# A change to a kernel

A Trainium2 kernel in raw Bass. Each change is traced through the code before it is run; then its result is given, and at the end why.

## The inputs

From the reference program:

~~~python
D_MODEL = 1024
BATCH = 1
SEQ = 1024
DEPTH = 1
M_WIDTH = D_MODEL // 2
M_HEADS = 4
M_HEAD_DIM = M_WIDTH // M_HEADS
M_CHUNK = 64
M_CONV = 4
N_WIDTH = D_MODEL - M_WIDTH
N_HEADS = 8
N_KV_GROUPS = 2
N_HEAD_DIM = N_WIDTH // N_HEADS
KV_WIDTH = N_KV_GROUPS * N_HEAD_DIM
CMP_BLOCK = 32
CMP_STRIDE = 16
CMP_HIDDEN = 2 * N_HEAD_DIM
SLC_BLOCK = 64
SLC_TOPK = 16
WINDOW = 512
NSA_Q_BLOCK = 32
ROPE_THETA = 10000.0
MOE_GROUPS = 4
EXPERTS_PER_GROUP = 8
N_EXPERTS = MOE_GROUPS * EXPERTS_PER_GROUP
TOP_K_IN_GROUP = 2
EXPERT_FF = D_MODEL // 2
MOE_ROW_BLOCK = 128
RMS_EPS = 1e-6
IN_WIDTHS = (M_WIDTH, M_WIDTH, M_WIDTH, M_WIDTH, M_HEADS, M_HEADS, N_WIDTH, KV_WIDTH, KV_WIDTH, KV_WIDTH, KV_WIDTH, KV_WIDTH, KV_WIDTH, 3 * N_HEADS)
IN_WIDTH = sum(IN_WIDTHS)
kernel_name = 'hybrid_mlstm_nsa_hmoe_block'
~~~

The reference program's inputs, by name, type and shape:

~~~text
x: float32 [1, 1024, 1024]
c: float32 [1, 1024]
positions: int32 [1, 1024]
ada_w: float32 [1, 1024, 6144]
ada_b: float32 [1, 6144]
norm_mix_pre: float32 [1, 1024]
norm_mix_post: float32 [1, 1024]
norm_ffn_pre: float32 [1, 1024]
norm_ffn_post: float32 [1, 1024]
w_in: float32 [1, 1024, 3360]
mlstm_conv_w: float32 [1, 4, 1024]
mlstm_gate_b: float32 [1, 8]
mlstm_head_norm: float32 [1, 512]
cmp_pe_k: float32 [1, 32, 64]
cmp_w1_k: float32 [1, 2048, 128]
cmp_w2_k: float32 [1, 128, 64]
cmp_pe_v: float32 [1, 32, 64]
cmp_w1_v: float32 [1, 2048, 128]
cmp_w2_v: float32 [1, 128, 64]
w_out: float32 [1, 1024, 1024]
router_grp_w: float32 [1, 1024, 4]
router_grp_b: float32 [1, 4]
router_exp_w: float32 [1, 1024, 32]
router_exp_b: float32 [1, 32]
expert_w1: float32 [1, 32, 1024, 512]
expert_w3: float32 [1, 32, 1024, 512]
expert_w2: float32 [1, 32, 512, 1024]
~~~

## The kernel

This version passes the check below. Parts that the changes do not touch are left out, as marked.

~~~python
from contextlib import ExitStack
import numpy as np
import concourse.bass as bass
from concourse import mybir
F32 = mybir.dt.float32
I32 = mybir.dt.int32
BF16 = mybir.dt.bfloat16
ALU = mybir.AluOpType
ACT = mybir.ActivationFunctionType
AX = mybir.AxisListType
P = 128
S = D = 1024
NT = S // P
KT = D // P
CH = S // 512
HD = 64
NH = 8
MH = 4
MW = 512
NEG = -1e30
EPS = 1e-6
NCMP = 63
NE = 32
NOV = 15
FF = 512
# ... lines 26 to 29 left out
MKT = 12294
# ... lines 31 to 33 left out
QT = RING0 + 8192
KSL, KWN, KCT = QT + 4096, QT + 5120, QT + 6144
VV = QT + 8224
MQT = VV + 2048
YM = MQT + 4096
# ... lines 39 to 41 left out
MH_SCALE = float(np.float32(P ** -0.5))
# ... lines 43 to 67 left out
        before = [("xT2", t - 1, 0), ("xT2", t - 1, 1)] if t else []
# ... lines 69 to 95 left out
def build(nc, d, out):
    JOB = job_list()
    ITEMS = ring_items(d)
    with ExitStack() as ctx:
        def sem(name):
            return ctx.enter_context(nc.semaphore(name))
        arena = ctx.enter_context(nc.sbuf_tensor("arena", [P, WORDS], F32))
        ps = ctx.enter_context(nc.psum_tensor("ps", [P, 8, 512], F32))
        def view(at, *shape, parts=P):
            n = int(np.prod(shape))
            v = arena[0:parts, at:at + n]
            if len(shape) == 2:
                v = v.rearrange("p (a b) -> p a b", b=shape[1])
            if len(shape) == 3:
                v = v.rearrange("p (a b c) -> p a b c", b=shape[1], c=shape[2])
            return v
        small = [SMALL]
        def tiny(*shape, parts=P, dt=F32):
            at = small[0]
            small[0] += int(np.prod(shape))
            assert small[0] <= WORDS
            v = view(at, *shape, parts=parts)
            return v if dt is F32 else v.bitcast(dt)
# ... lines 119 to 124 left out
        qT = view(QT, 4, S)
        kslT, kwnT = view(KSL, S), view(KWN, S)
        pairs_kv = [view(KCT + 1040 * a, 1040) for a in range(2)]
        vv = view(VV, NT, 4 * HD)
        yn, ym = view(MQT, NT, MW), view(YM, NT, MW)
# ... lines 130 to 145 left out
        wts, kw = [temp(MH, P) for _ in range(2)], [temp(MH, P) for _ in range(2)]
        num, inter = [temp(MH, P + 1) for _ in range(2)], [temp(MH, P + 1) for _ in range(2)]
        state = [temp(MH, P + 1) for _ in range(2)]
        junk_h = temp(MH, P)
# ... lines 150 to 157 stand in the diff
        mod = tiny(48)
        scale1, shift1, scale2, shift2 = (tiny(KT) for _ in range(4))
        sc_col = tiny(KT)
        ones = tiny(1)
        ada_sum = [view(at_, 4, 512) for at_ in (CONV, YM + 2048, CONV)]
        sum_sq, rstd = tiny(NT), tiny(NT)
        gate_b = tiny(8)
# ... lines 165 to 181 stand in the diff
        hop5 = tiny(8, 2, parts=4)
        gm32 = tiny(1, parts=32)
        vec = view(V1 + 2048, P, parts=124)
        hid = temp(2, 2, 64)
        pos_i, pos_f, ang, turns = view(MKT, S).bitcast(I32), view(MKT + S, S), view(MKT + 2 * S, S), view(MKT + 3 * S, S)
# ... lines 187 to 208 left out
        hbias_ready = sem("hbias_ready")
        decay_in, decay_masked, decay_exp = sem("decay_in"), sem("decay_masked"), sem("decay_exp")
# ... lines 211 to 222 stand in the diff
        xt = [view(E0 + D * i, D) for i in range(2)]
        yT = [view(E0 + D * (2 + i), KT, P) for i in range(2)]
# ... lines 225 to 255 left out
        hots, before, prefix, rank = route(NT, NE), route(NT, NE), route(NT, NE), route(NT, NE)
# ... lines 257 to 262 left out
        w13 = [[view(W + 4096 * n, KT, FF) for n in range(2)] for W in (W0, W1)]
        w2s = [view(W + 8192, 4, D) for W in (W0, W1)]
# ... lines 265 to 275 left out
        y2 = [view(W0 + D * (NG + i), D) for i in range(NG)]
        junk_g = view(W0 + 2 * NG * D, D)
# ... lines 278 to 285 stand in the diff
        x_sq, x_ms, x_sqrt, xn2_done = sem("x_sq"), sem("x_ms"), sem("x_sqrt"), sem("xn2_done")
        xn_stored = [sem(f"xn_stored{i}") for i in range(2)]
        exp_args, exps_done, hots_ready, slots_hot = sem("exp_args"), sem("exps_done"), sem("hots_ready"), sem("slots_hot")
        w13_in = [[sem(f"w{2 * n + 1}_in{i}") for n in range(2)] for i in range(2)]
        w2_in = [sem(f"w2_in{i}") for i in range(2)]
# ... lines 291 to 299 left out
        idx_seen, store_seen = sem("idx_seen"), sem("store_seen")
# ... lines 301 to 360 stand in the diff
            j = JOB[name]
            if j >= 8:
                eng.wait_ge(bank_read[j % 8], j // 8)
            return bank(name)
        def ready(eng, name):
            eng.wait_ge(psum_ready, JOB[name] + 1)
            return bank(name)
        def read(ins, name):
            ins.then_inc(bank_read[JOB[name] % 8], 1)
        def was_read(eng, name):
            eng.wait_ge(bank_read[JOB[name] % 8], JOB[name] // 8 + 1)
# ... lines 372 to 375 left out
        def end_stage(eng, k):
            eng.drain().then_inc(stage_end[k], 1)
            eng.wait_ge(stage_end[k], 4)
        def chain(eng, step):
            count = [0]
            def link(ins):
                count[0] += 1
                ins.then_inc(step, 1)
                eng.wait_ge(step, count[0])
# ... lines 385 to 390 left out
        def _(sp):
            rows = [(0, "ada_b"), (48, "norm_mix_pre"), (56, "norm_mix_post"), (64, "norm_ffn_pre"),
                    (72, "norm_ffn_post"), (80, "c"), (88, "mlstm_head_norm")]
            for at_row, name in rows:
                src = d[name].rearrange("(r p) -> r p", p=P)
                sp.dma_start(vec[at_row:at_row + src.shape[0], :], src).then_inc(vec_in, 16)
            sp.dma_start(vec[92:124, :], d["mlstm_conv_w"].rearrange("j (r p) -> (j r) p", p=P)).then_inc(vec_in, 16)
            def load_ring(i):
# ... lines 399 to 402 left out
                for col, part, src in ITEMS[i]:
# ... lines 404 to 406 left out
                    with nc.allow_non_contiguous_dma(reason="gate weights are 8 and 24 columns"):
                        sp.dma_start(dst[:, :, col:col + src.shape[2]], src).then_inc(ring_in[i % 3], 16)
# ... lines 409 to 412 left out
            with nc.allow_non_contiguous_dma(reason="small gate weights and columns, once"):
                for a, n in enumerate("kv"):
                    src = d["cmp_pe_" + n].rearrange("(j o) d -> o d j", o=2)
                    for o in range(2):
                        sp.dma_start(pairs_kv[a][o * HD:(o + 1) * HD, S:S + 16], src[o]).then_inc(const_in, 16)
            sp.dma_start(w2c[:, 0, :], d["cmp_w2_k"]).then_inc(const_in, 16)
            sp.dma_start(w2c[:, 1, :], d["cmp_w2_v"]).then_inc(const_in, 16)
            sp.dma_start(gate_b, d["mlstm_gate_b"].broadcast_to([P, 8])).then_inc(const_in, 16)
            sp.dma_start(freq, d["rope_cols"]).then_inc(const_in, 16)
            sp.dma_start(pos_i, d["positions"].broadcast_to([P, S])).then_inc(const_in, 16)
# ... lines 423 to 425 left out
            sp.dma_start(bc, d_nmx.rearrange("r l -> (r l)").rearrange("(a n) -> a n", a=1).broadcast_to([P, 32 * P])
                         .rearrange("p (h c l) -> p h c l", h=MH, c=NT)).then_inc(decay_in, 16)
            sp.dma_start(a_old, d_old.rearrange("r a -> a r").broadcast_to([P, 32])).then_inc(decay_in, 16)
# ... lines 429 to 437 stand in the diff
            sp.dma_start(b_router[:, 0:4], d["router_grp_b"].broadcast_to([P, 4])).then_inc(router_in, 16)
            sp.dma_start(b_router[:, 4:36], d["router_exp_b"].broadcast_to([P, NE])).then_inc(router_in, 16)
            sp.wait_ge(pool_e, 1)
            for b in range(NE, NB):
                sp.dma_start(d_y[b * P:(b + 1) * P, :].rearrange("p (a n) -> p a n", a=4),
                             zero_row.unsqueeze(1).broadcast_to([P, 4, 256])).then_inc(y_zeroed, 16)
# ... lines 444 to 449 stand in the diff
                    sp.dma_start(xt[t % 2], d["x"][(t + 2) * P:(t + 3) * P, :]).then_inc(xt_in[t % 2], 16)
                sp.wait_ge(xn2_done, t + 1)
                sp.dma_start(d_xn[t * P:(t + 1) * P, :], xn2[t % 2]).then_inc(xn_stored[t % 2], 16)
            sp.dma_start(w13[1][0], d["expert_w1"][1].rearrange("(k p) n -> p k n", p=P)).then_inc(w13_in[1][0], 16)
# ... lines 454 to 456 left out
            sp.dma_start(w13[1][1], d["expert_w3"][1].rearrange("(k p) n -> p k n", p=P)).then_inc(w13_in[1][1], 16)
            sp.wait_ge(stage_end["E"], 4)
            sp.wait_ge(xg_in[0], 16)
            sp.dma_start(w2s[1], d["expert_w2"][1].rearrange("(k p) n -> p k n", p=P)).then_inc(w2_in[1], 16)
            def load_weights(i, s):
                e = sp.value_load(block_tab[0:1, bass.ds(2 * i + s, 1)], min_val=0, max_val=NE - 1)
                sp.wait_ge(up_part[s], 2 * i + 1)
                for n, name in enumerate(("expert_w1", "expert_w3")):
                    sp.dma_start(w13[s][n], d[name][bass.ds(e, 1)].rearrange("a (k p) n -> p (a k) n", p=P))\
                      .then_inc(w13_in[s][n], 16)
                sp.wait_ge(down_done[s], i + 1)
                sp.dma_start(w2s[s], d["expert_w2"][bass.ds(e, 1)].rearrange("a (k p) n -> p (a k) n", p=P))\
                  .then_inc(w2_in[s], 16)
# ... lines 470 to 481 left out
        def _(pool):
            link = chain(pool, pool_step)
            link(nc.gpsimd.memset(ident, 0.0))
# ... lines 485 to 496 stand in the diff
            pool.wait_ge(psum_ready, JOB["ada03"] + 1)
            nc.gpsimd.memset(conv_raw[:, :, 0:3], 0.0).then_inc(pool_const, 1)
            pool.wait_ge(hop_out, 1)
            with nc.allow_non_contiguous_dma(reason="64 values each"):
# ... lines 501 to 515 left out
            pool.wait_ge(decay_in, 32)
# ... lines 517 to 522 stand in the diff
            link(nc.gpsimd.affine_select(out=upper, in_=ones_sq, compare_op=ALU.is_gt, fill=0.0, base=0,
                                         pattern=[[1, P]], channel_multiplier=-1))
            for v_, n_, b_ in ((iota32, NE, 0), (iota8, 8, 0), (iota4, 4, 0), (iota8m, 8, -64), (iota4m, 4, -64),
                               (iota15, NOV, 0), (iota48, NB, 0), (iota128, P, 0)):
                nc.gpsimd.iota(v_, [[1, n_]], base=b_, channel_multiplier=0, allow_small_or_imprecise_dtypes=True)
# ... lines 528 to 560 left out
        def _(act):
# ... lines 562 to 564 left out
            for c in range(CH):
                for t in range(4 * c, 4 * c + 4):
# ... lines 567 to 569 left out
                    nc.scalar.activation(junk[:, t % 2, :], xn[:, t, :], ACT.Square,
                                         accum_out=sum_sq[:, t:t + 1]).then_inc(sq_done, 1)
# ... lines 572 to 646 left out
            for t in range(NT):
                b = ready(act, ("mv", t))
                read(nc.scalar.activation(v1[:, t, :, 0:P], b.rearrange("p (h n) -> p h n", h=MH), ACT.Copy,
                                          scale=MH_SCALE), ("mv", t))
            act.wait_ge(hop_in, 96)
            for t in range(NT):
                b = ready(act, ("mo", t))
                read(nc.scalar.activation(ym[:, t, :], b, ACT.Sigmoid), ("mo", t))
            end_stage(act, "B")
            for a in range(2):
                act.wait_ge(hbias_ready, a + 1)
                b = ready(act, ("chid", a))
# ... lines 659 to 665 stand in the diff
                    last = nc.scalar.activation(bc[:, h, c, :], bc[:, h, c, :], ACT.Exp,
                                                bias=gcols[:, 0, 8 * h + c:8 * h + c + 1])
                last.then_inc(decay_exp, 1)
            def weigh_keys(c):
# ... lines 670 to 672 left out
                for h in range(MH):
                    r = 8 * h + c
                    last = nc.scalar.activation(kw[c % 2][:, h, :], b[:, P * h:P * h + P], ACT.Copy,
                                                scale=gcols[:, 3, r:r + 1])
                read(last, ("kr", c))
            weigh_keys(0)
            for c in range(NT):
                if c + 2 < NT:
                    weigh_keys(c + 1)
                for p in range(2):
# ... lines 683 to 685 left out
                    for h in range(2):
                        r = 8 * (2 * p + h) + c
                        last = nc.scalar.activation(inter[c % 2][:, 2 * p + h, :], b[:, 129 * h:129 * h + 129], ACT.Copy,
                                                    scale=gcols[:, 1, r:r + 1])
# ... lines 690 to 693 left out
                for h in range(MH):
                    last = nc.scalar.activation(junk_h[:, h, :], num[c % 2][:, h, 0:P], ACT.Square,
                                                scale=inv_den[:, c % 2, h:h + 1], accum_out=ssq4[:, c % 2, h:h + 1])
                last.then_inc(h_sq, 1)
                act.wait_ge(h_sq, c + 1)
                nc.scalar.activation(rs4[:, c % 2, :], ssq4[:, c % 2, :], ACT.Sqrt, scale=1.0 / P,
                                     bias=eps_col).then_inc(h_sqrt, 1)
# ... lines 701 to 730 stand in the diff
                if t >= 2:
                    act.wait_ge(psum_ready, JOB[("out", t - 2, 1)] + 1)
                read(nc.scalar.copy(yT[t % 2][:, 0:4, :], b.rearrange("p (k n) -> p k n", n=P)), ("yT", t, 0))
            def e_router(t):
# ... lines 735 to 737 left out
                for k in range(4):
                    last = nc.scalar.activation(h2T[:, k, :], b[:, P * k:P * k + P], ACT.Identity,
                                                scale=scale2[:, k:k + 1], bias=mod[:, 24 + k:25 + k])
                read(last, ("xT2", t, 0))
            e_turned(0)
            for t in range(NT):
# ... lines 744 to 756 left out
                nc.scalar.activation(junk_e, y_row, ACT.Square, accum_out=ys).then_inc(y_sq, 1)
# ... lines 758 to 761 left out
                nc.scalar.activation(junk_e, x2[:, t, :], ACT.Square, accum_out=xs_).then_inc(x_sq, 1)
# ... lines 763 to 766 left out
            nc.scalar.activation(dg, dg, ACT.Exp).then_inc(exps_done, 1)
            nc.scalar.activation(e2, e2, ACT.Exp).then_inc(exps_done, 1)
# ... lines 769 to 771 left out
            def silu_and_store(i, s):
                act.wait_ge(up_part[s], 2 * i + 2)
                nc.scalar.activation(act1[s], ps[:, 2, :], ACT.Silu).then_inc(silu_part[s], 1)
# ... lines 775 to 803 left out
        def _(pe):
# ... lines 805 to 903 left out
            for g in range(2):
                last = nc.tensor.matmul(b[HD * g:HD * g + HD, 0:NCMP], w2c[:, 0, :], hid[:, 0, g, 0:NCMP],
                                        start=True, stop=True)
            last_of(last)
# ... lines 908 to 914 stand in the diff
                at_c = slice(P * c, P * c + P)
                b = claim(pe, ("S", c))
# ... lines 917 to 932 left out
            for c in range(NT):
# ... lines 934 to 942 left out
                else:
# ... lines 944 to 1023 stand in the diff
                dgr = diag[i].rearrange("p k n -> p (k n)")
# ... lines 1025 to 1128 left out
        def _(dve):
# ... lines 1130 to 1257 left out
            for i, n in enumerate(("mq", "mk")):
                dst = (mqT, mkT)[i]
                for j in range(4):
# ... lines 1261 to 1265 left out
                    for s in range(1, 4):
                        ins = V.scalar_tensor_tensor(dst[:, j, :], conv_raw[:, m % 2, s:s + S], tap(s), dst[:, j, :],
# ... lines 1268 to 1270 left out
                    ins.then_inc(conv_done, 1)
# ... lines 1272 to 1283 left out
            link(V.tensor_tensor(gm_col[:, 1, :], mod[:, 40:48], cols[:, 72:80], ALU.mult))
            for a in range(2):
# ... lines 1286 to 1292 stand in the diff
                if c >= 2:
                    dve.wait_ge(psum_ready, JOB[("num", c - 2, 1)] + 1)
                read(V.tensor_tensor(wts[c % 2], b.rearrange("p (h n) -> p h n", h=MH), bc[:, :, c, :], ALU.mult),
                     ("S", c))
# ... lines 1297 to 1339 left out
            normalise(NT - 1)
# ... lines 1341 to 1385 stand in the diff
                ins = V.tensor_tensor(diag[i], bc_id, gm_col[:, i, :].unsqueeze(2).broadcast_to([P, KT, P]), ALU.mult)
            ins.then_inc(diag_ready, 1)
            for i, dst in enumerate((gm_row, gf_row)):
# ... lines 1389 to 1579 left out
~~~

## The check

Each version is built for the chip and then run in the instruction-level simulator with its race detector on. The run must end, and the outputs must be finite and agree with the reference within bounds. A version can fail by a data race, a semaphore race, a deadlock, NaN or inf, wrong values, a read of memory that it has not written, or a refusal by the build. The simulator fills memory that was never written with NaN and refuses most reads of bytes that still belong to an earlier tile.

## Change 1, to the kernel above

~~~diff
--- before.py
+++ after.py
@@ -150,8 +150,6 @@
         ident = tiny(P)
         ident_b = tiny(P // 2).bitcast(BF16)
         masks_at = small[0]
-        causal = tiny(P // 2).bitcast(BF16)
-        behind = tiny(P // 2).bitcast(BF16)
         cmask = tiny(NT * HD // 2).bitcast(BF16).rearrange("p (t n) -> p t n", n=HD)
         masks_end = small[0]
         cols = tiny(124)
@@ -165,17 +163,18 @@
         sgate = tiny(NT, 24)
         gcols = tiny(4, 32)
         a_old = tiny(32)
-        k_cmp = tiny(64)
-        v_cmp = tiny(2, HD)
+        k_pair = tiny(2, HD)
+        v_pair = tiny(2, HD)
         w2c = tiny(2, HD)
         hbias = tiny(2)
         freq = tiny(2)
         gm_col = tiny(2, KT)
         inv_den, ssq4, rs4, factor = (tiny(2, MH) for _ in range(4))
         eps_col = tiny(1)
-        nmax = tiny(4, 4)
-        sums = tiny(2, 3, 4)
-        rsum = tiny(3, 4)
+        nmax = tiny(8)
+        nmax_c = tiny(8)
+        sums = tiny(2, 3, 8)
+        rsum = tiny(3, 8)
         hop = tiny(2, parts=32)
         hop2 = tiny(3, parts=32)
         hop4 = tiny(8, 2, parts=4)
@@ -211,12 +210,13 @@
         h_den, h_sq, h_sqrt, state_zero = sem("h_den"), sem("h_sq"), sem("h_sqrt"), sem("state_zero")
         NB = 48
         small[0], late_end = masks_at, masks_end
-        probs = {"s": [view(MKT + S * h, S) for h in range(4)],
-                 "w": [view(MKT + 4 * S + 640 * h, 640) for h in range(4)],
-                 "c": [view(KCT + HD * h, HD) for h in range(4)]}
-        probs_T = [view(MKT + 4 * S + 4 * 640 + 512 * i, 512) for i in range(2)]
-        out_T = view(MKT + 5 * S + 4 * 640, 512)
-        scaled = view(KCT + 1280, 4, 2, HD)
+        probs = {"s": [[view(S * (4 * g + h), S) for h in range(4)] for g in range(2)],
+                 "w": [[view(MKT + 640 * (4 * g + h), 640) for h in range(4)] for g in range(2)]}
+        probs_c = view(KCT, 4, 2, HD)
+        probs_T = [[view(MKT + 5120 + 512 * (2 * i + g), 512) for g in range(2)] for i in range(2)]
+        out_T = [view(MKT + 7168 + 512 * k, 512) for k in range(2)]
+        scaled = [view(KCT + 512 + 512 * k, 8, HD) for k in range(2)]
+        mask_s, mask_w = view(10240, S), view(10240 + S, 640)
         zero_row = view(KCT + 1792, 256)
         ones_sq, upper = view(MKT + 9472, P), view(MKT + 9600, P)
         E0 = MKT
@@ -278,8 +278,9 @@
         d_xn = nc.dram_tensor("d_xn", (S, D), F32).ap()
         d_y = nc.dram_tensor("d_y", (NB * P, D), F32).ap()
         scores_ready, row_max, probs_ready = sem("scores_ready"), sem("row_max"), sem("probs_ready")
-        turned_ready, turned_read = sem("turned_ready"), [sem(f"turned_read{i}") for i in range(2)]
+        turn_done, turned_read = [[sem(f"{n}{g}") for g in range(2)] for n in ("turn_done", "turned_read")]
         pv_done, out_copied, heads_done = sem("pv_done"), sem("out_copied"), sem("heads_done")
+        out_turned, outs_read = sem("out_turned"), sem("outs_read")
         wout_scaled, pool_e, router_in, xt_in = sem("wout_scaled"), sem("pool_e"), sem("router_in"), [sem(f"xt_in{i}") for i in range(2)]
         diag_ready = sem("diag_ready")
         y_sq, y_ms, y_sqrt, x2_done = sem("y_sq"), sem("y_ms"), sem("y_sqrt"), sem("x2_done")
@@ -301,60 +302,74 @@
         y_in = [sem(f"y_in{i}") for i in range(4)]
         g_scaled, g_added, g_sq, g_sqrt, g_done = (sem(n) for n in ("g_scaled", "g_added", "g_sq", "g_sqrt", "g_done"))
         out_stored = [sem(f"out_stored{i}") for i in range(4)]
-        def key_blocks(x, kind):
-            t = x // 2
+        def key_blocks(t, kind):
             return [0] if kind == "c" else list(range(max(0, t - 4) if kind == "w" else 0, t + 1))
-        def key_count(x, kind):
-            return min(NCMP, 8 * (x // 2) + 7) if kind == "c" else P * len(key_blocks(x, kind))
-        def heads_of(kind):
-            return [None] if kind == "c" else [0, 1, 2, 3]
-        EVENTS, UNIT, TURN, PV_AT, LAST_TURN = [], {}, {}, {}, {}
+        def key_count(t, kind):
+            return P * len(key_blocks(t, kind))
+        EVENTS, UNIT, SCORES_AT, PV_AT = [], {}, {}, {}
+        BANKS, FREE_AT = {}, {}
+        TURN, TURNED_AT, LAST_TURN, BANK_BEFORE = {}, {}, {}, {}
+        units, bank_users, pairs = [0], {}, [0]
+        turned_count, bank_holder = [0, 0], [None, None]
         def event(*e):
             if e[0] == "scores":
-                UNIT[e[1:]] = len(UNIT)
-            if e[0] in ("turn", "out_turn"):
-                TURN[e] = len(TURN)
-                LAST_TURN[e[1:3]] = len(TURN)
+                _, t, kind, h = e
+                SCORES_AT[e[1:]] = len(SCORES_AT)
+                UNIT[e[1:]] = units[0]
+                if kind == "c":
+                    BANKS[e[1:]] = [pairs[0] % 2]
+                elif key_count(t, kind) <= 512:
+                    BANKS[e[1:]] = [pairs[0] % 2, 2 + pairs[0] % 2]
+                else:
+                    BANKS[e[1:]] = [0, 1, 2, 3]
+                pairs[0] += 1
+                FREE_AT[e[1:]] = max(bank_users.get(b, 0) for b in BANKS[e[1:]])
+                units[0] += 1 if kind == "c" else 2
+                for b in BANKS[e[1:]]:
+                    bank_users[b] = units[0]
+            if e[0] == "turn":
+                TURN[e[1:]] = len(TURN)
+                for g in range(1 if e[2] == "c" else 2):
+                    BANK_BEFORE[(e, g)] = bank_holder[g]
+                    turned_count[g] += 1
+                    TURNED_AT[(e[1:], g)] = turned_count[g]
+                    LAST_TURN[(e[1], e[2], g)] = turned_count[g]
+                    bank_holder[g] = e
+            if e[0] == "out_turn":
+                for g in range(2):
+                    BANK_BEFORE[(e, g)] = bank_holder[g]
+                    bank_holder[g] = e
             if e[0] == "values":
                 PV_AT[e[1:]] = len(PV_AT)
             EVENTS.append(e)
-        phases = [(x, kind) for x in range(2 * NT) for kind in "scw"]
-        def scores_during(x, kind):
-            ahead = {"c": [], "s": [(x, "w")], "w": [(x + 1, "s"), (x + 1, "c")] if x + 1 < 2 * NT else []}[kind]
-            return [(*phase, h) for phase in ahead for h in heads_of(phase[1])]
-        for kind in "sc":
-            for h in heads_of(kind):
-                event("scores", 0, kind, h)
-        for x, kind in phases:
-            blocks = key_blocks(x, kind)
-            nxt = scores_during(x, kind)
-            event("turn", x, kind, 0)
-            for b in range(len(blocks)):
-                if b + 1 < len(blocks):
-                    event("turn", x, kind, b + 1)
-                for j, n in enumerate(nxt):
-                    if j * len(blocks) // len(nxt) == b:
-                        event("scores", *n)
-                event("values", x, kind, b)
-                if kind == "s" and b == 0 and x:
-                    event("out_turn", x - 1, "o")
-            if kind == "w":
-                event("out_copy", x)
-        event("out_turn", 2 * NT - 1, "o")
-        def scores(u):
-            return ps[:, 2 * (u % 2):2 * (u % 2) + 2, :].rearrange("p a b -> p (a b)")
-        def evacuate_turned(eng, copy, e, mine):
-            q = TURN[e]
-            if q % 2 != mine:
-                return
-            _, x, kind, b = e
-            eng.wait_ge(turned_ready, q + 1)
+        steps = [(t, kind, b) for t in range(NT) for kind in "scw" for b in range(len(key_blocks(t, kind)))]
+        def scores_during(t, kind):
+            if kind == "s":
+                return [(t, "w", h) for h in range(4)]
+            return [(t + 1, "s", h) for h in range(4)] + [(t + 1, "c", None)] if kind == "w" and t + 1 < NT else []
+        for h in range(4):
+            event("scores", 0, "s", h)
+        event("scores", 0, "c", None)
+        event("turn", *steps[0])
+        for i, (t, kind, b) in enumerate(steps):
+            n_blocks, nxt = len(key_blocks(t, kind)), scores_during(t, kind)
+            if i + 1 < len(steps):
+                event("turn", *steps[i + 1])
+            for j, n in enumerate(nxt):
+                if j * n_blocks // len(nxt) == b:
+                    event("scores", *n)
+            if kind == "s" and b == 0 and t:
+                event("out_turn", t - 1)
+            event("values", t, kind, b)
+            if kind != "c" and b == n_blocks - 1:
+                event("out_copy", t, kind)
+        event("out_turn", NT - 1)
+        def evacuate_turned(eng, copy, e, g):
+            q = TURN[e[1:]]
+            eng.wait_ge(turn_done[g], TURNED_AT[(e[1:], g)])
             if q >= 2:
-                before = [PV_AT[f[1:]] for f in TURN if TURN[f] == q - 2 and f[0] == "turn"]
-                if before:
-                    eng.wait_ge(pv_done, before[0] + 1)
-            rows = key_count(x, kind) if kind == "c" else P
-            copy(probs_T[q % 2][0:rows, :], ps[0:rows, 4 + q % 2, :]).then_inc(turned_read[q % 2], 1)
+                eng.wait_ge(pv_done, q - 1)
+            copy(probs_T[q % 2][g], ps[:, 4 + g, :]).then_inc(turned_read[g], 1)
         def bank(name):
             return ps[:, JOB[name] % 8, :]
         def claim(eng, name):
@@ -429,9 +444,6 @@
             for i in range(IT_WOUT, IT_WOUT + 2):
                 load_ring(i)
             sp.wait_ge(stage_end["C"], 4)
-            for n, name in enumerate(("expert_w1", "expert_w3")):
-                sp.dma_start(w13[0][n], d[name][0].rearrange("(k p) n -> p k n", p=P)).then_inc(w13_in[0][n], 16)
-            sp.dma_start(w2s[0], d["expert_w2"][0].rearrange("(k p) n -> p k n", p=P)).then_inc(w2_in[0], 16)
             with nc.allow_non_contiguous_dma(reason="router weights, once"):
                 sp.dma_start(w_router[:, :, 0:4], d["router_grp_w"].rearrange("(k p) n -> p k n", p=P)).then_inc(router_in, 16)
                 sp.dma_start(w_router[:, :, 4:36], d["router_exp_w"].rearrange("(k p) n -> p k n", p=P)).then_inc(router_in, 16)
@@ -444,6 +456,9 @@
             sp.wait_ge(stage_end["D"], 4)
             for t in range(2):
                 sp.dma_start(xt[t], d["x"][t * P:(t + 1) * P, :]).then_inc(xt_in[t], 16)
+            for n, name in enumerate(("expert_w1", "expert_w3")):
+                sp.dma_start(w13[0][n], d[name][0].rearrange("(k p) n -> p k n", p=P)).then_inc(w13_in[0][n], 16)
+            sp.dma_start(w2s[0], d["expert_w2"][0].rearrange("(k p) n -> p k n", p=P)).then_inc(w2_in[0], 16)
             for t in range(NT):
                 sp.wait_ge(x2_done, t + 1)
                 if t + 2 < NT:
@@ -485,12 +500,8 @@
             link(nc.gpsimd.affine_select(out=ident, in_=ident, compare_op=ALU.not_equal, fill=1.0, base=0,
                                          pattern=[[-1, P]], channel_multiplier=1))
             link(nc.gpsimd.tensor_copy(ident_b, ident))
-            link(nc.gpsimd.memset(causal, 0.0))
-            link(nc.gpsimd.affine_select(out=causal, in_=causal, compare_op=ALU.is_ge, fill=NEG, base=0,
-                                         pattern=[[-1, P]], channel_multiplier=1))
-            link(nc.gpsimd.memset(behind, 0.0))
-            link(nc.gpsimd.affine_select(out=behind, in_=behind, compare_op=ALU.is_gt, fill=NEG, base=0,
-                                         pattern=[[1, P]], channel_multiplier=-1))
+            link(nc.gpsimd.memset(k_pair, 0.0))
+            link(nc.gpsimd.memset(v_pair, 0.0))
             link(nc.gpsimd.memset(cmask, 0.0))
             nc.gpsimd.affine_select(out=cmask, in_=cmask, compare_op=ALU.is_ge, fill=NEG, base=-31,
                                     pattern=[[P, NT], [-16, HD]], channel_multiplier=1).then_inc(pool_const, 1)
@@ -517,6 +528,13 @@
             for c in range(NT):
                 nc.gpsimd.affine_select(out=bc[:, :, c, :], in_=bc[:, :, c, :], compare_op=ALU.is_ge, fill=NEG, base=0,
                                         pattern=[[0, MH], [1, P]], channel_multiplier=-1).then_inc(decay_masked, 1)
+            link(nc.gpsimd.memset(mask_s, 0.0))
+            link(nc.gpsimd.memset(mask_w, 0.0))
+            for m in (mask_s[:, S - P:S], mask_w[:, 512:640]):
+                nc.gpsimd.affine_select(out=m, in_=m, compare_op=ALU.is_ge, fill=NEG, base=0,
+                                        pattern=[[-1, P]], channel_multiplier=1)
+            nc.gpsimd.affine_select(out=mask_w[:, 0:P], in_=mask_w[:, 0:P], compare_op=ALU.is_gt, fill=NEG, base=0,
+                                    pattern=[[1, P]], channel_multiplier=-1)
             end_stage(pool, "C")
             nc.gpsimd.memset(zero_row, 0.0).then_inc(pool_e, 1)
             link(nc.gpsimd.memset(ones_sq, 1.0))
@@ -659,7 +677,10 @@
                 read(nc.scalar.activation(hid[:, a, :, :], b[:, 0:P].rearrange("p (g n) -> p g n", g=2), ACT.Silu,
                                           bias=hbias[:, a:a + 1]), ("chid", a))
             b = ready(act, "vcmp")
-            read(nc.scalar.copy(v_cmp[0:NCMP], b[0:NCMP, 0:P].rearrange("p (g n) -> p g n", g=2)), "vcmp")
+            for g in range(2):
+                rows = slice(HD * g, HD * g + NCMP)
+                last = nc.scalar.copy(v_pair[rows, g, :], b[rows, 0:HD])
+            read(last, "vcmp")
             for c in range(NT):
                 act.wait_ge(decay_masked, c + 1)
                 for h in range(MH):
@@ -701,30 +722,29 @@
             end_stage(act, "C")
             for e in EVENTS:
                 if e[0] == "scores":
-                    _, x, kind, h = e
-                    u, n = UNIT[e[1:]], key_count(x, kind)
-                    act.wait_ge(row_max, u + 1)
-                    if x:
-                        act.wait_ge(turned_ready, LAST_TURN[(x - 1, kind)])
-                    if x >= 2:
-                        act.wait_ge(heads_done, x - 1)
-                    k = "csw".index(kind)
+                    _, t, kind, h = e
+                    u = UNIT[e[1:]]
+                    if t >= 2:
+                        act.wait_ge(heads_done, t - 1)
                     if kind == "c":
-                        for h in range(4):
-                            last = nc.scalar.activation(probs["c"][h][:, 0:n], scores(u)[:, HD * h:HD * h + n], ACT.Exp,
-                                                        bias=nmax[:, u % 4, h:h + 1], accum_out=sums[:, x % 2, k, h:h + 1])
+                        act.wait_ge(row_max, u + 1)
+                        nc.scalar.activation(probs_c, probs_c, ACT.Exp).then_inc(probs_ready, 1)
                     else:
-                        last = nc.scalar.activation(probs[kind][h][:, 0:n], scores(u)[:, 0:n], ACT.Exp,
-                                                    bias=nmax[:, u % 4, 0:1], accum_out=sums[:, x % 2, k, h:h + 1])
-                    last.then_inc(probs_ready, 1)
+                        n = key_count(t, kind)
+                        for g in range(2):
+                            act.wait_ge(row_max, u + g + 1)
+                            p_ = probs[kind][g][h][:, 0:n]
+                            nc.scalar.activation(p_, p_, ACT.Exp, scale=-1.0, bias=nmax[:, (u + g) % 8:(u + g) % 8 + 1],
+                                                 accum_out=sums[:, t % 2, "csw".index(kind), 2 * h + g:2 * h + g + 1])\
+                              .then_inc(probs_ready, 1)
                 if e[0] == "turn":
                     evacuate_turned(act, nc.scalar.copy, e, 0)
                 if e[0] == "out_copy":
-                    x = e[1]
-                    act.wait_ge(pv_done, PV_AT[(x, "w", len(key_blocks(x, "w")) - 1)] + 1)
-                    if x:
-                        act.wait_ge(turned_ready, LAST_TURN[(x - 1, "o")])
-                    nc.scalar.copy(out_T, ps[:, 6, :]).then_inc(out_copied, 1)
+                    _, t, kind = e
+                    act.wait_ge(pv_done, PV_AT[(t, kind, len(key_blocks(t, kind)) - 1)] + 1)
+                    if t:
+                        act.wait_ge(out_turned, t)
+                    nc.scalar.copy(out_T["sw".index(kind)], ps[:, 6, :]).then_inc(out_copied, 1)
             end_stage(act, "D")
             def e_turned(t):
                 b = ready(act, ("yT", t, 0))
@@ -908,7 +928,7 @@
             was_read(pe, ("chid", 1))
             b = claim(pe, "vcmp")
             for g in range(2):
-                last = nc.tensor.matmul(b[0:NCMP, HD * g:HD * g + HD], hid[:, 1, g, 0:NCMP], w2c[:, 1, :],
+                last = nc.tensor.matmul(b[HD * g:HD * g + NCMP, 0:HD], hid[:, 1, g, 0:NCMP], w2c[:, 1, :],
                                         start=True, stop=True)
             last_of(last)
             def scores_and_keys(c):
@@ -944,80 +964,84 @@
                     pe.wait_ge(state_zero, 1)
                 heads("int", c, mqT[:, :, P * c:P * c + P], state[c % 2])
             end_stage(pe, "C")
-            def free_turn_bank(q):
-                if q >= 2:
-                    f = [f for f in TURN if TURN[f] == q - 2][0]
-                    if f[0] == "out_turn":
-                        pe.wait_ge(heads_done, f[1] + 1)
-                    else:
-                        pe.wait_ge(turned_read[q % 2], sum(1 for g in TURN if g[0] == "turn" and TURN[g] % 2 == q % 2 and TURN[g] < q))
-                return ps[:, 4 + q % 2, :]
+            def free_turn_bank(e, g):
+                held = BANK_BEFORE[(e, g)]
+                if held is not None and held[0] == "out_turn":
+                    pe.wait_ge(outs_read, held[1] + 1)
+                elif held is not None:
+                    pe.wait_ge(turned_read[g], TURNED_AT[(held[1:], g)])
+                return ps[:, 4 + g, :]
             for e in EVENTS:
                 if e[0] == "scores":
-                    _, x, kind, h = e
-                    t, g = divmod(x, 2)
-                    u, n = UNIT[e[1:]], key_count(x, kind)
-                    half = slice(HD * g, HD * g + HD)
-                    sc = scores(u)
-                    if u >= 2:
-                        pe.wait_ge(probs_ready, u - 1)
+                    _, t, kind, h = e
+                    at_t = slice(P * t, P * t + P)
+                    banks = BANKS[e[1:]]
+                    if FREE_AT[e[1:]]:
+                        pe.wait_ge(row_max, FREE_AT[e[1:]])
                     if kind == "c":
-                        for h in range(4):
-                            nc.tensor.matmul(sc[:, HD * h:HD * h + n], qT[half, h, P * t:P * t + P], k_cmp[half, 0:n],
-                                             start=True, stop=False)
-                            last = nc.tensor.matmul(sc[:, HD * h:HD * h + n], ident_b, cmask[:, t, 0:n], start=False, stop=True)
+                        b = ps[:, banks[0], :]
+                        nc.tensor.matmul(b.rearrange("p (a n) -> p a n", n=HD), ident_b,
+                                         cmask[:, t, :].unsqueeze(1).broadcast_to([P, 8, HD]), start=True, stop=False)
+                        for h_ in range(4):
+                            last = nc.tensor.matmul(b[:, P * h_:P * h_ + P], qT[:, h_, at_t], k_pair.rearrange("p g n -> p (g n)"),
+                                                    start=False, stop=(h_ == 3))
                     else:
                         src = kslT if kind == "s" else kwnT
-                        first = key_blocks(x, kind)[0]
-                        for at_ in range(0, n, 512):
+                        first, n = P * key_blocks(t, kind)[0], key_count(t, kind)
+                        for i, at_ in enumerate(range(0, n, 512)):
                             w = min(512, n - at_)
-                            far = kind == "w" and t >= 4 and at_ == 0
-                            near = at_ + w == n
-                            last = nc.tensor.matmul(sc[:, at_:at_ + w], qT[half, h, P * t:P * t + P],
-                                                    src[half, P * first + at_:P * first + at_ + w],
-                                                    start=True, stop=not (near or far))
-                            if far:
-                                last = nc.tensor.matmul(sc[:, 0:P], ident_b, behind, start=False, stop=not near)
-                            if near:
-                                last = nc.tensor.matmul(sc[:, n - P:n], ident_b, causal, start=False, stop=True)
+                            for g in range(2):
+                                half = slice(HD * g, HD * g + HD)
+                                b = ps[:, banks[g * len(banks) // 2 + i], 0:w]
+                                last = nc.tensor.matmul(b, qT[half, h, at_t], src[half, first + at_:first + at_ + w],
+                                                        start=True, stop=True)
                     last.then_inc(scores_ready, 1)
                 if e[0] == "turn":
-                    _, x, kind, b = e
-                    bank_ = free_turn_bank(TURN[e])
-                    n = key_count(x, kind)
-                    if b == 0:
-                        pe.wait_ge(probs_ready, UNIT[(x, kind, heads_of(kind)[-1])] + 1)
-                    for h in range(4):
-                        w = n if kind == "c" else P
-                        last = nc.tensor.transpose(bank_[0:w, P * h:P * h + P], probs[kind][h][:, P * b:P * b + w], ident)
-                    last.then_inc(turned_ready, 1)
+                    _, t, kind, i = e
+                    if kind == "c":
+                        b = free_turn_bank(e, 0)
+                        pe.wait_ge(probs_ready, UNIT[(t, "c", None)] + 1)
+                        for h in range(4):
+                            last = nc.tensor.transpose(b[:, P * h:P * h + P], probs_c[:, h].rearrange("p g n -> p (g n)"), ident)
+                        last.then_inc(turn_done[0], 1)
+                    else:
+                        b = [free_turn_bank(e, g) for g in range(2)]
+                        for h in range(4):
+                            for g in range(2):
+                                if i == 0:
+                                    pe.wait_ge(probs_ready, UNIT[(t, kind, h)] + g + 1)
+                                last = nc.tensor.transpose(b[g][:, P * h:P * h + P], probs[kind][g][h][:, P * i:P * i + P], ident)
+                                if h == 3:
+                                    last.then_inc(turn_done[g], 1)
                 if e[0] == "values":
-                    _, x, kind, b = e
-                    t, g = divmod(x, 2)
-                    q = TURN[("turn", x, kind, b)]
-                    pe.wait_ge(turned_read[q % 2], sum(1 for f in TURN if f[0] == "turn" and TURN[f] % 2 == q % 2 and TURN[f] <= q))
+                    _, t, kind, i = e
+                    q = TURN[e[1:]]
+                    for g in range(1 if kind == "c" else 2):
+                        pe.wait_ge(turned_read[g], TURNED_AT[(e[1:], g)])
                     if kind == "c":
-                        if x:
-                            pe.wait_ge(heads_done, x)
-                        n = key_count(x, kind)
+                        if t:
+                            pe.wait_ge(heads_done, t)
                         for h in range(4):
-                            last = nc.tensor.matmul(ps[:, 7, HD * h:HD * h + HD], probs_T[q % 2][0:n, P * h:P * h + P],
-                                                    v_cmp[0:n, g, :], start=True, stop=True)
+                            last = nc.tensor.matmul(ps[:, 7, P * h:P * h + P], probs_T[q % 2][0][:, P * h:P * h + P],
+                                                    v_pair.rearrange("p g n -> p (g n)"), start=True, stop=True)
                     else:
-                        if x and kind == "s" and b == 0:
-                            pe.wait_ge(out_copied, x)
-                        lo = HD * "sw".index(kind)
-                        blocks = key_blocks(x, kind)
-                        last = nc.tensor.matmul(ps[lo:lo + HD, 6, :], vv[:, blocks[b], 2 * lo + HD * g:2 * lo + HD * g + HD],
-                                                probs_T[q % 2], start=(b == 0), stop=(b == len(blocks) - 1))
+                        k = "sw".index(kind)
+                        blocks = key_blocks(t, kind)
+                        if i == 0 and (t or k):
+                            pe.wait_ge(out_copied, 2 * t + k)
+                        for g in range(2):
+                            last = nc.tensor.matmul(ps[HD * g:HD * g + HD, 6, :],
+                                                    vv[:, blocks[i], P * k + HD * g:P * k + HD * g + HD],
+                                                    probs_T[q % 2][g], start=(i == 0), stop=(i == len(blocks) - 1))
                     last.then_inc(pv_done, 1)
                 if e[0] == "out_turn":
-                    x = e[1]
-                    bank_ = free_turn_bank(TURN[e])
-                    pe.wait_ge(out_copied, x + 1)
-                    for h in range(4):
-                        last = nc.tensor.transpose(bank_[:, P * h:P * h + P], out_T[:, P * h:P * h + P], ident)
-                    last.then_inc(turned_ready, 1)
+                    t = e[1]
+                    b = [free_turn_bank(e, g) for g in range(2)]
+                    for k in range(2):
+                        pe.wait_ge(out_copied, 2 * t + k + 1)
+                        for h in range(4):
+                            last = nc.tensor.transpose(b[k][:, P * h:P * h + P], out_T[k][:, P * h:P * h + P], ident)
+                    last.then_inc(out_turned, 1)
             end_stage(pe, "D")
             pe.wait_ge(diag_ready, 1)
             for i in range(2):
@@ -1286,7 +1310,10 @@
                 b = ready(dve, ("chid", a))
                 V.tensor_copy(hbias[:, a:a + 1], b[:, P:P + 1]).then_inc(hbias_ready, 1)
             b = ready(dve, "kcmp")
-            read(V.tensor_copy(k_cmp[:, 0:NCMP], b[:, 0:NCMP]), "kcmp")
+            for g in range(2):
+                half = slice(HD * g, HD * g + HD)
+                last = V.tensor_copy(k_pair[half, g, 0:NCMP], b[half, 0:NCMP])
+            read(last, "kcmp")
             def weights(c):
                 dve.wait_ge(decay_exp, c + 1)
                 b = ready(dve, ("S", c))
@@ -1341,45 +1368,60 @@
             end_stage(dve, "C")
             for e in EVENTS:
                 if e[0] == "scores":
-                    _, x, kind, h = e
-                    u, n = UNIT[e[1:]], key_count(x, kind)
-                    dve.wait_ge(scores_ready, u + 1)
-                    if u >= 4:
-                        dve.wait_ge(probs_ready, u - 3)
+                    _, t, kind, h = e
+                    u, banks = UNIT[e[1:]], BANKS[e[1:]]
+                    dve.wait_ge(scores_ready, SCORES_AT[e[1:]] + 1)
                     if kind == "c":
-                        m = nmax[:, u % 4, :]
-                        ins = V.tensor_reduce(m, scores(u)[:, 0:4 * HD].rearrange("p (h n) -> p h n", h=4)[:, :, 0:n], AX.X,
-                                              ALU.max, negate=True)
-                        if x < 2:
-                            link(ins)
-                            ins = V.tensor_scalar(m, m, 1e20, None, ALU.min)
+                        b = ps[:, banks[0], :].rearrange("p (a n) -> p a n", n=HD)
+                        if t:
+                            dve.wait_ge(turn_done[0], LAST_TURN[(t - 1, "c", 0)])
+                        link(V.tensor_reduce(nmax_c, b, AX.X, ALU.max, negate=True))
+                        if t == 0:
+                            link(V.tensor_scalar(nmax_c, nmax_c, 1e20, None, ALU.min))
+                        V.tensor_tensor(probs_c.rearrange("p h g n -> p (h g) n"), b,
+                                        nmax_c.unsqueeze(2).broadcast_to([P, 8, HD]), ALU.add).then_inc(row_max, 1)
                     else:
-                        ins = V.tensor_reduce(nmax[:, u % 4, 0:1], scores(u)[:, 0:n], AX.X, ALU.max, negate=True)
-                    ins.then_inc(row_max, 1)
-                if e[0] == "turn":
+                        n = key_count(t, kind)
+                        mask = mask_w if kind == "w" and t >= 4 else mask_s[:, S - n:S]
+                        for g in range(2):
+                            if t:
+                                dve.wait_ge(turn_done[g], LAST_TURN[(t - 1, kind, g)])
+                            if u + g >= 8:
+                                dve.wait_ge(probs_ready, u + g - 7)
+                            b0 = banks[g * len(banks) // 2]
+                            V.tensor_tensor_reduce(probs[kind][g][h][:, 0:n],
+                                                   ps[:, b0:b0 + 2, :].rearrange("p a n -> p (a n)")[:, 0:n] if n > 512 else ps[:, b0, 0:n],
+                                                   mask, -1.0, 3e38, ALU.add, ALU.min,
+                                                   nmax[:, (u + g) % 8:(u + g) % 8 + 1]).then_inc(row_max, 1)
+                if e[0] == "turn" and e[2] != "c":
                     evacuate_turned(dve, V.tensor_copy, e, 1)
+                if e[0] == "turn" and e[2] == "c":
+                    t = e[1]
+                    dve.wait_ge(probs_ready, UNIT[(t, "c", None)] + 1)
+                    link(V.tensor_reduce(sums[:, t % 2, 0, :], probs_c.rearrange("p h g n -> p (h g) n"), AX.X, ALU.add))
                 if e[0] == "out_turn":
-                    x = e[1]
-                    t, g = divmod(x, 2)
-                    dve.wait_ge(probs_ready, UNIT[(x, "w", 3)] + 1)
-                    s_ = sums[:, x % 2]
+                    t = e[1]
+                    dve.wait_ge(probs_ready, UNIT[(t, "w", 3)] + 2)
+                    s_ = sums[:, t % 2]
                     if t == 0:
                         link(V.tensor_scalar(s_[:, 0, :], s_[:, 0, :], 1e-30, None, ALU.max))
                     link(V.reciprocal(rsum, s_))
-                    link(V.tensor_tensor(rsum, rsum, sgate[:, t, 12 * g:12 * g + 12].rearrange("p (h k) -> p k h", k=3), ALU.mult))
-                    y = yn[:, t, 256 * g:256 * g + 256].rearrange("p (h n) -> p h n", h=4)
-                    dve.wait_ge(pv_done, PV_AT[(x, "c", 0)] + 1)
-                    V.tensor_tensor(y, ps[:, 7, 0:4 * HD].rearrange("p (h n) -> p h n", h=4),
-                                    rsum[:, 0, :].unsqueeze(2).broadcast_to([P, 4, HD]), ALU.mult)
-                    q = TURN[e]
-                    dve.wait_ge(turned_ready, q + 1)
-                    ins = V.tensor_tensor(scaled, ps[:, 4 + q % 2, :].rearrange("p (h k n) -> p h k n", h=4, k=2),
-                                          rsum[:, 1:3, :].rearrange("p k h -> p h k").unsqueeze(3).broadcast_to([P, 4, 2, HD]),
-                                          ALU.mult)
-                    ins.then_inc(heads_done, 1)
-                    dve.wait_ge(heads_done, x + 1)
-                    link(V.tensor_tensor(y, y, scaled[:, :, 0, :], ALU.add))
-                    link(V.tensor_tensor(y, y, scaled[:, :, 1, :], ALU.add))
+                    link(V.tensor_tensor(rsum.rearrange("p k (h g) -> p k h g", g=2), rsum.rearrange("p k (h g) -> p k h g", g=2),
+                                         sgate[:, t, :].rearrange("p (g h k) -> p k h g", g=2, h=4), ALU.mult))
+                    dve.wait_ge(out_turned, t + 1)
+                    for k in range(2):
+                        last = V.tensor_tensor(scaled[k], ps[:, 4 + k, :].rearrange("p (a n) -> p a n", n=HD),
+                                               rsum[:, 1 + k, :].unsqueeze(2).broadcast_to([P, 8, HD]), ALU.mult)
+                    last.then_inc(outs_read, 1)
+                    y = yn[:, t, :].rearrange("p (g h n) -> p h g n", g=2, h=4)
+                    dve.wait_ge(pv_done, PV_AT[(t, "c", 0)] + 1)
+                    V.tensor_tensor(y, ps[:, 7, :].rearrange("p (h g n) -> p h g n", h=4, g=2),
+                                    rsum[:, 0, :].rearrange("p (h g) -> p h g", g=2).unsqueeze(3).broadcast_to([P, 4, 2, HD]),
+                                    ALU.mult).then_inc(heads_done, 1)
+                    dve.wait_ge(outs_read, t + 1)
+                    dve.wait_ge(heads_done, t + 1)
+                    for k in range(2):
+                        link(V.tensor_tensor(y, y, scaled[k].rearrange("p (h g) n -> p h g n", g=2), ALU.add))
             end_stage(dve, "D")
             bc_id = ident.unsqueeze(1).broadcast_to([P, KT, P])
             for i in range(2):
~~~

### Trace

1. Hunks in order.
 - Tiny area: `causal` and `behind` go; `k_pair`, `v_pair` [P,2,64] replace `k_cmp`, `v_cmp`; `nmax`, `nmax_c`, `sums`, `rsum` are resized.
 - Views: `probs` s at words 0..8191, w at MKT, `probs_c` and `scaled` at KCT, `probs_T`, `out_T`, masks at 10240.
 - Semaphores: `turned_ready` goes; `turn_done[2]`, `out_turned`, `outs_read` come.
 - Event builder: both groups g handled in one step t; PSUM banks 0-3 scores, 4-5 turns, 6 outputs, 7 compressed.
 - SP: expert 0 loads move from stage C's end to stage D's end.
 - Pool: memsets of the pairs, building of `mask_s`, `mask_w` in stage C.
 - ACT: split `vcmp` copy, exponentials in place, turn copies for g=0, two output copies per t.
 - PE: `vcmp` output rows, scores, turns, values, output turns.
 - DVE: split `kcmp` copy, fused mask and row minimum, turn copies for g=1, the combination.

2. Tiny space. Removed: 2·64 = 128 words. Added: `k_pair` +64, `v_pair` 0, nmax 16 to 8+8 = 0, `sums` 24 to 48, `rsum` 12 to 24. The net is -28, so the upper limit is safe. The reused region `masks_at..masks_end` shrinks from 384 to 256 words; its later users and any assertion on `late_end` are left out.

3. Views. The w probabilities end at MKT+5120, `probs_T` at MKT+7168, `out_T` at MKT+8192; `ones_sq` starts at MKT+9472. `probs_c` ends at KCT+512, `scaled` at KCT+1536, and `zero_row` starts at KCT+1792. No overlap there. The masks end at 10240+1024+640 = 11904, below MKT = 12294. What else sits in words 0..11904 during stage C is left out. The expert 0 load, which may share those words, now follows `sp.wait_ge(stage_end["D"], 4)`.

4. Are the masks ready for DVE? Both memsets are linked, three selects touch disjoint columns, then `end_stage(pool, "C")` drains, and DVE passes `end_stage(dve, "C")`. Closed by that drain. Sense: `mask_s[:, S-n:S]` has the causal block last; `mask_w` keeps k > p in the first block, which is a window of 512. Correct.

5. Compressed operands. `k_pair` and `v_pair` are block diagonal by partition half, with zeros from linked memsets. Column 63 needs p+128t-31-1008 >= 0; the maximum is 1023-1039, so it is always masked. The bf16 mask matmul writes all 512 columns with `start=True`, setting the bits; the four fp32 matmuls then add. The Trainium skill's PSUM page gives exactly that add where the bit is set. Values: `v_pair` as [(g n),(g d)] matches the transposed rows (g n). At t=0 the `min` with 1e20 keeps fully masked rows at exp(-1e30) = 0. Sound.

6. Score banks. Small units use banks p%2 and 2+p%2; large ones use 0..3, with g reading `banks[2g]` and the following bank. The two row tiles g=0 and g=1 therefore write different banks, as the TensorE and PSUM rules ask. Reuse waits `row_max` at the cumulative unit count, which DVE raises once per unit. Closed by `pe.wait_ge(row_max, FREE_AT[e[1:]])`.

7. Indices of the combination. Scores column 128h+64g; `sums` index 2h+g; `rsum` viewed (h g); `sgate` as (g h k); `yn` as (g h n). All agree. `sums[:, t%2]` is overwritten by ACT only after `heads_done` >= t-1. `nmax` slot (u+g)%8 waits `probs_ready` >= u+g-7. These close.

8. Now the event order, by hand.
 `for h in range(4): event("scores", 0, "s", h)` gives units 0..7, then `("scores",0,"c",None)` unit 8, then `turn(0,s,0)`.
 `steps` begins (0,s,0), (0,c,0), (0,w,0), (1,s,0), (1,s,1).
 i=0, step (0,s,0): `turn(0,c,0)`; `nxt` is the four w units, all at b=0 since j*1//4 = 0, units 9..16; `values(0,s,0)`; `out_copy(0,s)`.
 i=1, step (0,c,0): `turn(0,w,0)`, whose scores were emitted at i=0; `nxt` is empty; `values(0,c,0)`.
 i=2, step (0,w,0): n_blocks = 1. The body first runs `if i + 1 < len(steps): event("turn", *steps[i + 1])`, that is `turn(1,s,0)`. Only afterwards does `for j, n in enumerate(nxt)` emit `scores(1,s,0)` to `scores(1,s,3)` and `scores(1,c)`, all at b=0 because j*1//5 = 0.

9. Suspicion: does the PE turn need those later scores? PE walks `for e in EVENTS` in order. At `turn(1,s,0)`, i == 0, so for h=0, g=0 it issues `pe.wait_ge(probs_ready, UNIT[(t, kind, h)] + g + 1)`. UNIT[(1,s,0)] is 8 (s) + 1 (c) + 8 (w) = 17, so the wait is for 18.
 `probs_ready` is raised only by ACT, once per unit, after `row_max`; DVE raises `row_max` for unit 17 only after `dve.wait_ge(scores_ready, SCORES_AT[...] + 1)`. SCORES_AT[(1,s,0)] = 4+1+4 = 9, so 10 score events are needed. Before the turn PE has issued exactly nine. The tenth stands after the wait in PE's own stream, and a wait is not passed by later matmuls of that stream: the Trainium skill allows only weight loads to be pulled ahead of matmuls in flight.
 So `probs_ready` can reach 17 at most and PE waits for 18 for ever.

10. Could anything else raise it? Every `probs_ready` increment in the printed stage D lines is ACT's, one per unit, and ACT on its side also stalls: at `turn(1,s,0)` its `evacuate_turned` waits `turn_done[0]`, and DVE likewise waits `turn_done[1]`, both from PE. Nothing breaks the cycle.

11. Is it only t=0? For t=1 the w phase has 2 blocks: j*2//5 gives 0,0,0,1,1, so `scores(2,s,3)` falls in b=1 after `turn(2,s,0)`, and that turn waits for h=3 as well. For t=2, three blocks: 0,0,1,1,2, so only the c score follows and the order is sound; with five blocks the split is 0,1,2,3,4, sound as well. The first trip is already stuck.

12. Does PE reach it? Earlier waits: `turn(0,s,0)` needs units up to 7, `turn(0,c,0)` needs 9, `turn(0,w,0)` needs 17 by h=3, g=1; all of these scores precede. `values(0,s,0)` needs `turned_read` 1 on both groups. `values(0,w,0)` is behind the stuck turn. The turn banks freed before `turn(1,s,0)` are those of `turn(0,w,0)`, copied by ACT and DVE after `pv_done` >= q-1 with q=2, that is 1, from `values(0,s,0)`. PE gets there.

13. Weighing. Unseen matters (the late region's space, occupants of the mask words in stage C) could fail sooner, but no printed line shows it. The cycle at `turn(1,s,0)` is met on every schedule, before any output is written, so the forecast is a run in which PE, ACT and DVE stop in stage D.

Verdict before the run: it deadlocks (chance of passing: 3 in 100).

### Result

The version deadlocked.

~~~text
DeadlockException: Deadlock detected!
simulate(): machine quiescent with 40 timeline(s) still parked — deadlock:
  core 0 I-1044: parked on SemWait { wait: SyncWait { sync_type: semaphore, id: 161, ant_name: Some("turn_done0"), wait_mode: sem_ge_imm, wait_value: Some(4), wait_reg: None }, receive_overhead_ns: 4 }
  core 0 I-157: parked on SemWait { wait: SyncWait { sync_type: semaphore, id: 148, ant_name: Some("stage_endD"), wait_mode: sem_ge_imm, wait_value: Some(4), wait_reg: None }, receive_overhead_ns: 0 }
  core 0 I-2965: parked on SemWait { wait: SyncWait { sync_type: semaphore, id: 160, ant_name: Some("probs_ready"), wait_mode: sem_ge_imm, wait_value: Some(18), wait_reg: None }, receive_overhead_ns: 29 }
  core 0 I-404: parked on SemWait { wait: SyncWait { sync_type: semaphore, id: 148, ant_name: 
~~~

## Trying a fix

Step 9 found this fault: I-2965, parked on `probs_ready` at 18, is PE in turn (1,s,0). I-1044, on `turn_done0` at 4, is ACT copying that turn. The message is cut inside the entry of I-404. Emitting each block's scores before the next turn also cures step 11's t=1 case.

~~~diff
--- before.py
+++ after.py
@@ -354,9 +354,9 @@
         for i, (t, kind, b) in enumerate(steps):
             n_blocks, nxt = len(key_blocks(t, kind)), scores_during(t, kind)
-            if i + 1 < len(steps):
-                event("turn", *steps[i + 1])
             for j, n in enumerate(nxt):
                 if j * n_blocks // len(nxt) == b:
                     event("scores", *n)
+            if i + 1 < len(steps):
+                event("turn", *steps[i + 1])
             if kind == "s" and b == 0 and t:
                 event("out_turn", t - 1)
~~~

Every score unit of a tile now precedes its first turn, also for t=1, and the turn still precedes the current values. Bank, `heads_done`, `turned_read` and `pv_done` waits then all point to earlier events, and their counts are rebuilt from the new order. What remains is whatever the deadlock hid: the combination at tile 0, the larger score units, occupants of the mask words and the moved expert load. Chance of passing: 80 in 100.

The patched version passed the check.

The run confirms that the reordered event list ends with right values; it was not run on a chip. The fault is cured, but with more order than needed: turns at s steps also fall behind w scores, though only the last w steps of t=0 and t=1 required it, so part of that look-ahead is given up. "Every score unit of a tile now precedes its first turn" is false for w units: `scores(0,w,h)` follows `turn(0,s,0)`.

## Why change 1 failed

The rule, from the code, is that a wait cannot be met by work queued behind it in the same stream. The TensorE page lets only weight loads pass matmuls, so a chip would hang too (not run). Before the change, `event("turn", x, kind, 0)` was emitted only at the start of its own phase, after the previous phase's scores.

The trace in hindsight. Steps 8 and 9 decided it, and step 10's closed cycle holds. Step 11's second stuck trip, t=1 with `scores(2,s,3)` after `turn(2,s,0)`, recounts correctly but was not run; the patched version removes it. Step 13's doubt that left-out lines might fail first is settled, since the deadlock is what was reported. The mask words and the late region in steps 2 and 3 rested on left-out lines; the patched version leaves them alone and passes.

To carry over. When a change moves a waiting step earlier in an engine's stream, follow each semaphore value it waits for back through the other engines, and check that none depends on work queued behind the wait in that same stream. Where the order is generated, check every phase length: here the w phases of one block and of two blocks both put the turn before scores it needs, and the longer ones do not.
